# A change to a kernel

A Trainium2 kernel in raw Bass. Each change is traced through the code before it is run; then its result is given, and at the end why.

## The inputs

From the reference program:

~~~python
D_MODEL = 1024
BATCH = 1
SEQ = 512
DEPTH = 2
CHUNK = 64
Q_BLOCK = 128
N_HEADS = 4
HEAD_DIM = 128
BRANCH_W = N_HEADS * HEAD_DIM
RET_DK = HEAD_DIM
RET_DV = HEAD_DIM
GLA_DK = HEAD_DIM // 2
GLA_DV = HEAD_DIM
GLA_LOWRANK = 16
GLA_TAU = 16.0
FOX_D = HEAD_DIM
N_BRANCH = 3
D_FF = 2816
CONV_W = 3
ROPE_BASE = 10000.0
EPS = 1e-6
IN_SPLITS = (
    N_HEADS * RET_DK, N_HEADS * RET_DK, N_HEADS * RET_DV, N_HEADS * RET_DV,
    N_HEADS * GLA_DK, N_HEADS * GLA_DK, N_HEADS * GLA_DV, GLA_LOWRANK, N_HEADS * GLA_DV,
    N_HEADS * FOX_D, N_HEADS * FOX_D, N_HEADS * FOX_D, N_HEADS,
)
IN_W = sum(IN_SPLITS)
F32 = jnp.float32
N_MIXERS = 2
POOL_WINDOWS = (2, 4, 8, 16)
N_POOL_GROUPS = len(POOL_WINDOWS)
POOL_GROUP_DIM = D_MODEL // N_POOL_GROUPS
HEAD_DIM_2 = 64
N_HEADS_2 = D_MODEL // HEAD_DIM_2
D_ATTN = N_HEADS_2 * HEAD_DIM_2
ATTN_PATTERNS = ((128, 1), (512, 4), (2048, 16))
N_ATTN_GROUPS = len(ATTN_PATTERNS)
ROPE_THETA = 10000.0
NEG_INF = -1e30
def setup_inputs(seed=0):
    out = dict(first_inputs(seed))
    for name, value in second_inputs(seed + 1).items():
        if name != "x":
            out[name + "_2"] = value
    return out
def setup_inputs(seed=0):
    import zlib
    import numpy as np
    out = dict(_drawn_inputs(seed))
    spreads = {}
    factors = {'norm1_g': 4.917,
     'norm2_g': 5.738,
     'b_gla_a': 6.53,
     'b_fox_f': 6.911,
     'ret_norm_g': 8.0,
     'gla_norm_g': 8.0,
     'q_norm_g': 8.0,
     'k_norm_g': 8.0,
     'b_mg': 8.0,
     'b_conv': 8.0,
     'norm_mix_2': 8.0,
     'norm_ffn_2': 8.0,
     'pool_scale_2': 8.0,
     'attn_w_qkv_2': 3.392,
     'attn_w_out_2': 3.322}
    for name, (base, spread) in spreads.items():
        noise = np.random.default_rng([zlib.crc32(name.encode()), seed]).standard_normal(out[name].shape)
        drawn = base * np.exp(spread * noise) if base else spread * noise
        out[name] = jnp.asarray(drawn.astype(out[name].dtype))
    for name, factor in factors.items():
        out[name] = (out[name] * factor).astype(out[name].dtype)
    return out
~~~

## The kernel

This version passes the check below. Parts that the changes do not touch are left out, as marked.

~~~python
from contextlib import ExitStack
from itertools import chain
import concourse.bass as bass
import numpy as np
from concourse import mybir
F32 = mybir.dt.float32
F32R = mybir.dt.float32r
ALU = mybir.AluOpType
ACT = mybir.ActivationFunctionType
AXX = mybir.AxisListType.X
S = 512
D = 1024
# ... lines 13 to 104 left out
    def up(self, *keys):
        self.n += self.step
        for key in keys:
            key = key if isinstance(key, tuple) else (key,)
            if self.sure:
                assert self.table[key] == self.n, (self.sem, key)
            else:
                assert key not in self.table, key
            self.table[key] = self.n
        return self.sem, self.step
    def at(self, *key):
        if self.sure:
            return self.sem, self.table[key]
        return self.sem, 1
# ... lines 119 to 123 left out
    def wait_ge(self, *waits):
        for w in waits:
            if w is None:
                continue
            sem, value = w
            if self.met.get(id(sem), 0) < value:
                self.met[id(sem)] = value
                self.e.wait_ge(sem, value)
# ... lines 132 to 136 left out
class Marks:
    def __init__(self, sem):
        self.const = Mark(sem("const_set"))
        self.dense = Mark(sem("dense_product"))
        self.attn = Mark(sem("attention_product"))
# ... lines 142 to 146 left out
        self.aattn = Mark(sem("act_attention"))
        self.anorm = Mark(sem("act_norm"))
        self.vtake = Mark(sem("dve_evicted"))
        self.vattn = Mark(sem("dve_attention"))
# ... lines 151 to 170 left out
        self.I, self.T, self.out, self.m, self.raw, self.t, self.bank = I, T, out, marks, raw, t, bank
# ... lines 172 to 186 left out
        self.e, self.q, self.K, self.m, self.t, self.bank, self.I = e, Waits(e), K, K.m, K.t, K.bank, K.I
# ... lines 188 to 232 left out
    P.half_left = False
    for l in range(DEPTH):
        P.layer_begins(l)
        P.order = BIG4
# ... lines 237 to 240 left out
        P.order = ["b0", "b1"]
        weave(P.ret_attention(l), beside(P.fox_inputs(l), ada, 16))
        P.order = BIG3
# ... lines 244 to 250 left out
        P.order = BIG4
# ... lines 252 to 264 left out
        P.order = BIG3
    P.order = BIG4
# ... lines 267 to 277 left out
    P.order = BIG4
# ... lines 279 to 287 left out
class TensorSteps(Steps):
    def __init__(self, e, K):
        super().__init__(e, K)
        self.free = {b: None for b in K.bank}
# ... lines 292 to 327 left out
        self.free[b] = freed()
# ... lines 329 to 383 left out
    def head_rows(self, parts, ready, keys):
        e, q, ident = self.e, self.q, self.t["ident"]
        q.wait_ge(*ready, *[self.free[b] for b, _, _ in parts])
        for j in range(4):
            for b, r, row in parts:
                c = 32 * r + j
                r = slice(32 * r, 32 * r + 32)
                mm = e.matmul(self.bank[b][:, j * 128:j * 128 + 128], bc(ident[r, c:c + 1], 128), row[r, :], start=True,
                              stop=True)
        mm.then_inc(*self.m.stat.up(*keys))
    def spread(self, cols, b, ready, key, n=4):
        e, q = self.e, self.q
        q.wait_ge(ready, self.free[b])
        for r in range(n):
            mm = e.transpose(self.bank[b][:, r * 128:r * 128 + 128], bc(cols[:, r:r + 1], 128), self.t["ident"][:, :])
        mm.then_inc(*self.m.stat.up(key))
    def sums(self, nid, hf):
# ... lines 401 to 403 left out
        q.wait_ge(m.vnorm.at("ss", nid, 6, part_of(nid, 6, hf)), m.anorm.at("sq", nid, 7, part_of(nid, 7, hf)),
# ... lines 405 to 410 left out
        self.free[b] = m.anorm.at("sd", nid, hf)
# ... lines 412 to 422 left out
    def startup(self):
        e, q, m, t = self.e, self.q, self.m, self.t
        q.wait_ge(m.const.at("eps"))
        for j, n in ((4, 56), (0, 117), (1, 66), (2, 117), (3, 66)):
            b = ("s0", "s1")[j % 2]
            q.wait_ge(self.free[b], *[p.at(0) for p in m.par], m.con.at(0))
            e.transpose(self.bank[b][:, 0:n], t["PST"][0:n, j, :], t["ident"][0:n, 0:n]).then_inc(*m.stat.up(("par", j)))
# ... lines 430 to 435 left out
    def ada_row(self, i, b, gs=range(4)):
        e, q, m, t = self.e, self.q, self.m, self.t
        out = self.bank[b]
        q.wait_ge(m.anorm.at("ca"), self.free[b])
# ... lines 440 to 459 left out
        self.free[b] = m.vnorm.at("mod", 0, i)
    def first_sums(self):
        e, q, m, t = self.e, self.q, self.m, self.t
        st = self.bank["t1"]
        q.wait_ge(m.vnorm.at("ss", 0, 6, "w"), m.anorm.at("sq", 0, 7, "w"), self.free["t1"])
# ... lines 465 to 469 left out
        self.free["t1"] = m.anorm.at("sd", 0, 1)
# ... lines 471 to 519 left out
        self.free[b] = m.vnorm.at("mod", l, q_)
    def turn_x(self, ks):
        e, q, m, t = self.e, self.q, self.m, self.t
        for k in ks:
# ... lines 524 to 526 left out
            for r in range(4):
                mm = e.transpose(self.bank[b][:, r * 128:r * 128 + 128], t["XS"][:, r, k * 128:k * 128 + 128],
                                 t["ident"][:, :])
            mm.then_inc(*m.stat.up(("x", k)))
            self.free[b] = (m.vnorm if k % 2 else m.anorm).at("x", k)
# ... lines 532 to 545 left out
        e, q, m, t, bank, free = self.e, self.q, self.m, self.t, self.bank, self.free
# ... lines 547 to 581 left out
    def fox_inputs(self, l):
        m, t, bank = self.m, self.t, self.bank
# ... lines 584 to 590 left out
        for i in range(8):
            key = ("fq", l, i) if i < 4 else ("fk", l, i - 4)
# ... lines 593 to 611 left out
    def fox_norm(self, l):
        m, t = self.m, self.t
        for h in range(4):
            if h % 2 == 0:
# ... lines 616 to 621 left out
                for i in (h, 4 + h, 1 + h, 5 + h):
                    self.free[HEAD_BANKS[2 * (i % 2) + i // 4]] = m.vattn.at("fn", l, i)
            yield None
    def fox_attention(self, l):
        e, q, m, t, bank, free = self.e, self.q, self.m, self.t, self.bank, self.free
        steps = [(h, i) for h in range(4) for i in range(4)]
        def bias(h):
            q.wait_ge(m.vtake.at("cum", l), m.room.at("fbr", l), m.vnorm.at("bothR"), free["o"])
            e.matmul(bank["o"][:, :], bc(t["bothR"][64:128, h:h + 1], 128), t["FBR"][64:128, :], start=True,
                     stop=True).then_inc(*m.attn.up(("fc", l, h)))
            free["o"] = m.aattn.at("fc", l, h)
        def score(n):
            h, i = steps[n]
# ... lines 635 to 643 stand in the diff
            h, i = steps[n]
            b = f"t{n % 2}"
            q.wait_ge(m.vattn.at("fp", l, n), free[b])
            for j in range(i + 1):
                mm = e.transpose(bank[b][:, j * 128:j * 128 + 128], t["foxP"][:, n % 3, j * 128:j * 128 + 128],
                                 t["ident"][:, :])
            mm.then_inc(*m.attn.up(("ft", l, n)))
            free[b] = m.aattn.at("ft", l, n)
        def value(h):
            q.wait_ge(m.aattn.at("ft", l, 4 * h + 3), *[m.atake.at("fv", l, c, u) for c in range(2) for u in range(2)],
# ... lines 654 to 682 left out
        e, q, m, t, bank, free = self.e, self.q, self.m, self.t, self.bank, self.free
# ... lines 684 to 695 left out
        e, q, m, t, bank, free = self.e, self.q, self.m, self.t, self.bank, self.free
# ... lines 697 to 893 left out
    def attn_inputs(self):
# ... lines 895 to 899 left out
        def turn_values():
            for p in turned:
                b = self.take_bank(("avr", p))
                q.wait_ge(m.atake.at("avt", p), self.free[b])
                for n in range(4):
                    c = slice(n * 128, n * 128 + 128)
                    mm = e.transpose(self.bank[b][:, c], t["aV"][:, c], t["ident"][:, :])
# ... lines 907 to 943 left out
        e, q, m, t, bank, free = self.e, self.q, self.m, self.t, self.bank, self.free
# ... lines 945 to 954 left out
    def attn_turn(self, s):
        e, q, m, t, bank, free = self.e, self.q, self.m, self.t, self.bank, self.free
# ... lines 957 to 959 left out
        for hh in range(2):
            for j in range(nt):
                c = 128 * (hh * nt + j)
                mm = e.transpose(bank[b][:, c:c + 128], t["aP"][:, s % 3, hh, j * 128:j * 128 + 128], t["ident"][:, :])
        mm.then_inc(*m.attn.up(("at", s)))
        free[b] = m.aattn.at("at", s)
    def attn_value(self, s):
        e, q, m, t, bank, free = self.e, self.q, self.m, self.t, self.bank, self.free
# ... lines 968 to 985 left out
    def attn_order(self):
        e, q, m, t, bank, free = self.e, self.q, self.m, self.t, self.bank, self.free
        V = t["aG"]
        q.wait_ge(m.vattn.at("msum", 0), free["t1"])
        for n in range(4):
            for r in range(4):
                mm = e.matmul(bank["t1"][32 * n:32 * n + 32, r:r + 5:4], t["ident"][:, r:128:4], V[:, n:n + 5:4],
# ... lines 993 to 996 left out
        m, free = self.m, self.free
# ... lines 998 to 1002 left out
    def finish(self):
        e, q, m, t, bank, free = self.e, self.q, self.m, self.t, self.bank, self.free
        def turn(r, u):
# ... lines 1006 to 1008 left out
            for k in range(4 * u, 4 * u + 4):
                q.wait_ge(m.vnorm.at("y", 1) if r >= 2 and k == 7 else m.anorm.at("y", k, part_of(8, k, r // 2)))
                mm = e.transpose(bank[b][:, (k % 4) * 128:(k % 4) * 128 + 128], t["X"][:, k, r * 128:r * 128 + 128],
                                 t["ident"][:, :])
            mm.then_inc(*m.stat.up(("turned", i)))
            free[b] = m.anorm.at("row_out", i) if u else m.vnorm.at("row_out", i)
# ... lines 1015 to 1029 left out
class ScalarSteps(Steps):
# ... lines 1031 to 1034 left out
    def split(self, n):
        e, q, m, t, K = self.e, self.q, self.m, self.t, self.K
        while self.split_to <= n and self.split_to <= max(K.chunks, default=-1):
            c = self.split_to
            self.split_to += 1
            if c in K.chunks and K.chunks[c]["split"]:
                w = K.chunks[c]["width"]
                q.wait_ge(*K.loaded(c))
                e.activation(t["hi"][:, c % NSLOT, 0:w], K.raw[:, c % NSLOT, 0:w], ACT.Copy).then_inc(*m.hi.up(c))
# ... lines 1044 to 1080 left out
    def rstd(self, st, n, width, ready, out, key):
        self.q.wait_ge(ready)
        self.e.activation(out, st[:, 0:n], ACT.Sqrt, bias=self.t["eps"][:, 0:1], scale=1.0 / width).then_inc(*key)
    def square(self, nid, d, part, ready):
# ... lines 1085 to 1087 left out
        if d == 0:
            q.wait_ge(m.stat.at("sum", nid - 1, 1) if nid else None)
            e.activation(t["SS"][:, c], t["X"][:, 0, c], ACT.Square).then_inc(*m.anorm.up(("sq", nid, 0, part)))
# ... lines 1091 to 1093 left out
        e.activation(t["SQ"][:, d % 2, c], t["X"][:, d, c], ACT.Square).then_inc(*m.anorm.up(("sq", nid, d, part)))
# ... lines 1095 to 1099 left out
    def weigh(self, nid, d, part):
        t, c = self.t, cols_of(part)
        if nid == 8 and (d, part) != (7, 1):
            self.e.activation(t["X"][:, d, c], t["X"][:, d, c], ACT.Copy,
                              scale=t["PAR"][:, 544 + d:545 + d]).then_inc(*self.m.anorm.up(("y", d, part)))
    def x_norm(self, nid):
        e, q, m, t = self.e, self.q, self.m, self.t
        B = None if nid >= 4 else t["MOD"][:, nid // 2, 24 * (nid % 2):24 * (nid % 2) + 8]
        for hf in range(2):
            b = ("t1", "s1")[hf]
            c = halves_of(hf)
            self.rstd(self.bank[b], 2, D, m.stat.at("sum", nid, hf), t["RS"][:, 2 * hf:2 * hf + 2],
                      m.anorm.up(("sd", nid, hf)))
            yield None
            for k in range(KD):
                q.wait_ge(m.vnorm.at("nt", nid, hf, k))
                if B is None:
                    e.activation(t["HH"][:, k, c], t["NT"][:, k % 4, :], ACT.Copy).then_inc(*m.anorm.up(("hh", nid, hf, k)))
                else:
                    q.wait_ge(m.vnorm.at("mods", nid // 2, nid % 2))
                    e.activation(t["HH"][:, k, c], t["NT"][:, k % 4, :], ACT.Identity,
                                 bias=B[:, k:k + 1]).then_inc(*m.anorm.up(("hh", nid, hf, k)))
                if hf == 0 and k == 3:
                    yield None
            yield None
    def startup(self):
        e, q, m, t = self.e, self.q, self.m, self.t
        q.wait_ge(m.const.at("eps"))
        e.activation(t["RS"][:, 8:9], t["eps"][:, 0:1], ACT.Silu)
# ... lines 1129 to 1136 stand in the diff
            q.wait_ge(m.vnorm.at("nt", 0, 1, k))
            e.activation(t["HH"][:, k, :], t["NT"][:, 2 * (k % 2):2 * (k % 2) + 2, :].rearrange("p h c -> p (h c)"),
                         ACT.Identity, bias=t["MOD"][:, 0, k:k + 1]).then_inc(*m.anorm.up(("hh", 0, 1, k)))
    def prologue(self):
        m, t = self.m, self.t
        self.e.activation(t["RS"][:, 9:10], t["eps"][:, 0:1], ACT.Sqrt)
        self.turn_x(range(8))
        self.split(1)
        self.rstd(self.bank["t1"], 4, D, m.stat.at("sum", 0, 1), t["RS"][:, 0:4], m.anorm.up(("sd", 0, 0), ("sd", 0, 1)))
# ... lines 1146 to 1156 left out
    def turn_x(self, ks):
        e, q, m, t = self.e, self.q, self.m, self.t
        for k in ks:
            b = ("s0", "s1", "o", "t0")[k % 4]
            if k % 2 == 0:
                q.wait_ge(m.stat.at("x", k))
                e.activation(t["X"][:, k, :], self.bank[b][:, :], ACT.Copy).then_inc(*m.anorm.up(("x", k)))
            self.square(0, k, "w", (m.vnorm if k % 2 else m.anorm).at("x", k))
# ... lines 1165 to 1168 left out
    def rope(self, key, half, scale, tmp, kept, after=None):
# ... lines 1170 to 1172 left out
        for p in range(0, 128, 2 * half):
            for d, s in ((p, p + half), (p + half, p)):
                a = e.activation(tmp[d:d + half, :], out[s:s + half, :], ACT.Copy, scale=scale)
# ... lines 1176 to 1181 left out
    def ret_values(self, l, c):
        e, q, m, t = self.e, self.q, self.m, self.t
        def take(u):
# ... lines 1185 to 1188 left out
            e.activation(N, N, ACT.Copy, scale=-1.0 / 128).then_inc(*m.atake.up(("rvm", l, c, u)))
# ... lines 1190 to 1197 left out
        e, q, m, t, bank = self.e, self.q, self.m, self.t, self.bank
# ... lines 1199 to 1209 left out
    def fox_inputs(self, l):
# ... lines 1211 to 1217 left out
        e.activation(FFT[z, :], FFT[z, :], ACT.Exp, scale=-1.0).then_inc(*m.atake.up(("fexp", l)))
        q.wait_ge(m.atake.at("fexp", l))
        e.activation(FFT[z, :], FFT[z, :], ACT.Ln, bias=t["one"][z, 0:1]).then_inc(*m.atake.up(("fln", l)))
        for i in range(8):
            key = ("fq", l, i) if i < 4 else ("fk", l, i - 4)
# ... lines 1223 to 1228 left out
            if i == 2:
                q.wait_ge(m.vtake.at("scan", l), m.room.at("fbr", l))
                e.activation(t["FBR"][z, :], FFR[z, :], ACT.Copy, scale=-1.0).then_inc(*m.atake.up(("cumh", l)))
        for c in range(2):
            def take(u, c=c):
                key = ("fv", l, c, u)
                q.wait_ge(m.dense.at(*key), m.stat.at("fsum", l, 1))
                e.activation(t["fv"][:, 2 * u:2 * u + 2, c * 256:c * 256 + 256],
                             self.bank[self.K.where.get(key, "b0")][:, :].rearrange("p (t c) -> p t c", t=2),
                             ACT.Copy).then_inc(*m.atake.up(key))
# ... lines 1239 to 1245 left out
    def fox_attention(self, l):
        e, q, m, t, bank = self.e, self.q, self.m, self.t, self.bank
        P, PT = t["foxP"], t["foxT"]
        CB = [t["foxC0"], t["foxC1"]]
        steps = [(h, i) for h in range(4) for i in range(4)]
        def bias(h):
            q.wait_ge(m.attn.at("fc", l, h), m.vattn.at("fm", l, 4 * (h - 2) + 3) if h >= 2 else None)
            e.activation(CB[h % 2][:, :], bank["o"][:, :], ACT.Copy).then_inc(*m.aattn.up(("fc", l, h)))
# ... lines 1254 to 1258 left out
        def turned(n):
# ... lines 1260 to 1262 left out
            q.wait_ge(m.attn.at("ft", l, n), m.attn.at("fo", l, h - 2) if h >= 2 else None)
            e.activation(dst, bank[f"t{n % 2}"][:, 0:128 * (i + 1)].rearrange("p (j c) -> p j c", c=128),
                         ACT.Copy).then_inc(*m.aattn.up(("ft", l, n)))
        def value(h):
            q.wait_ge(m.attn.at("fo", l, h))
            e.activation(t["EfH"][:, h, :], bank["o"][:, :], ACT.Copy).then_inc(*m.aattn.up(("ef", l, h)))
# ... lines 1269 to 1280 left out
    def gla_inputs(self, l):
        e, q, m, t = self.e, self.q, self.m, self.t
        def keep_k(u):
            key = ("gk", l, u)
            q.wait_ge(m.dense.at(*key))
            e.activation(t["gk"][:, 2 * u:2 * u + 2, :],
                         self.bank[self.K.where.get(key, "b0")][:, :].rearrange("p (t c) -> p t c", t=2),
                         ACT.Copy).then_inc(*m.atake.up(key))
        yield from self.project_rows(keep_k)
        for c in range(2):
            def keep_v(u, c=c):
                key = ("gv", l, c, u)
                q.wait_ge(m.dense.at(*key))
                e.activation(t["gv"][:, 2 * u:2 * u + 2, c * 256:c * 256 + 256],
                             self.bank[self.K.where.get(key, "b0")][:, :].rearrange("p (t c) -> p t c", t=2),
                             ACT.Copy).then_inc(*m.atake.up(key))
            yield from self.project_rows(keep_v)
        for c in range(2):
# ... lines 1299 to 1301 left out
            e.activation(t["gq"][:, c, :], self.bank[self.K.where.get(key, "b0")][:, :], ACT.Copy,
                         scale=64 ** -0.5).then_inc(*m.atake.up(key))
    def gla_attention(self, l):
        e, q, m, t, bank = self.e, self.q, self.m, self.t, self.bank
# ... lines 1306 to 1310 left out
        for u in range(2):
            q.wait_ge(m.aattn.at("gabs", l, u))
            e.activation(TA[:, u, :], TA[:, u, :], ACT.Exp, scale=-1.0).then_inc(*m.aattn.up(("gexp", l, u)))
# ... lines 1314 to 1318 left out
        for u in range(2):
            q.wait_ge(m.attn.at("gd", l, u))
            e.activation(ED[:, u, :], bank[f"t{u}"][:, :], ACT.Exp, scale=1.0 / 16).then_inc(*m.aattn.up(("gd", l, u)))
        q.wait_ge(m.attn.at("ga", l))
        e.activation(AD[:, 0:16], bank["s0"][:, 0:16], ACT.Exp, scale=1.0 / 16).then_inc(*m.aattn.up(("ga", l)))
# ... lines 1324 to 1339 left out
    def gated(self, l, which):
# ... lines 1341 to 1343 left out
        for h in range(4):
# ... lines 1345 to 1349 left out
            e.activation(EH[:, h, :], G[:, h, :], ACT.Copy).then_inc(*m.atake.up(("gateh", l, which, h)))
    def mixing(self, l, dp, branches):
# ... lines 1352 to 1366 left out
        for d in (2 * dp, 2 * dp + 1) if n == 1 else ():
            q.wait_ge(m.vtake.at("mixed", l, d, 1))
            e.activation(t["MH"][:, d, :], t["MX"][:, d % 2, :], ACT.Copy).then_inc(*m.atake.up(("mh", l, d)))
# ... lines 1370 to 1403 left out
    def ffn_jobs(self, i, j):
        e, q, m, t = self.e, self.q, self.m, self.t
        f, b = j // 2, j // 2 % 2
        CB, PAR = t["CB"], t["PAR"]
        if j % 2:
            q.wait_ge(m.vtake.at("gateup", i, f))
            e.activation(t["FH"][:, f, :], CB[:, b, :], ACT.Copy).then_inc(*m.atake.up(("fh", i, f)))
# ... lines 1411 to 1414 left out
        if i >= 2:
            e.activation(CB[:, b, :], out[:, :], ACT.Silu).then_inc(*m.atake.up(("silu", i, f)))
# ... lines 1417 to 1419 left out
        e.activation(CB[:, b, :], out[:, :], ACT.Identity, scale=PAR[:, w2:w2 + 1],
                     bias=PAR[:, bias:bias + 1]).then_inc(*m.atake.up(("tap", i, f)))
        q.wait_ge(m.vtake.at("conv", i, f))
        e.activation(CB[:, b, :], CB[:, b, :], ACT.Silu).then_inc(*m.atake.up(("silu", i, f)))
    def ffn_up(self, i):
        yield from self.projects(range(2 * KF), (1, 3, 5, 7)[i], lambda j: self.ffn_jobs(i, j))
    def pool_mixer(self):
        e, q, m, t = self.e, self.q, self.m, self.t
        def high(d):
            q.wait_ge(m.vtake.at("mean", d))
            e.activation(t["PH"][:, d, :], self.bank[POOL_BANKS[d % 2]][:, :], ACT.Copy).then_inc(*m.atake.up(("ph", d)))
        def scaled(d):
            q.wait_ge(m.dense.at("z", d))
            e.activation(t["ZH"][:, d, :], self.bank[self.K.where.get(("z", d), "b0")][:, :], ACT.Copy,
                         scale=t["PAR"][:, 552 + d:553 + d]).then_inc(*m.atake.up(("z", d)))
        def take(j):
# ... lines 1436 to 1440 left out
            e.activation(t["U"][:, d % 2, 16:16 + S], self.bank[self.K.where.get(key, "b0")][:, :],
                         ACT.Copy).then_inc(*m.atake.up(key))
# ... lines 1443 to 1462 left out
    def attn_inputs(self):
# ... lines 1464 to 1470 left out
        def keep_rows(u):
            key = ("av", 0, u)
            q.wait_ge(m.dense.at(*key))
            e.activation(t["av"][:, 2 * u:2 * u + 2, 0:256],
                         self.bank[self.K.where.get(key, "b0")][:, :].rearrange("p (t c) -> p t c", t=2),
                         ACT.Copy).then_inc(*m.atake.up(key))
        def keep_tile(p):
            out = self.bank[self.K.where.get(("avt", p), "b0")]
            q.wait_ge(m.dense.at("avt", p), m.attn.at("avr", p - 1) if p > 2 else None)
            if p < 3:
                a = e.activation(t["aV"][:, :], out[:, :], ACT.Copy)
# ... lines 1482 to 1485 left out
        def turn_values():
            for p in turned:
                q.wait_ge(m.attn.at("avr", p))
                e.activation(t["av"][:, :, p * 128:p * 128 + 128],
                             self.bank[self.K.where.get(("avr", p), "b0")][:, :].rearrange("p (t c) -> p t c", t=4),
                             ACT.Copy).then_inc(*m.atake.up(("av", p, 0)))
# ... lines 1492 to 1527 left out
    def attn_heads(self):
        e, q, m, t, bank = self.e, self.q, self.m, self.t, self.bank
        def exp(s):
# ... lines 1531 to 1533 left out
            for hh in range(2):
                c = 4 * (2 * p + hh) + n
                P = t["aP"][:, s % 3, hh, 0:w]
                a = e.activation(P, P, ACT.Exp, scale=-1.0, bias=t["aM"][:, c:c + 1], accum_out=t["aDEN"][:, c:c + 1])
            a.then_inc(*m.aattn.up(("ae", s)))
        def turned(s):
# ... lines 1540 to 1542 left out
            e.activation(t["aPT"][:, c:c + w], bank[f"t{s % 2}"][:, 0:w], ACT.Copy).then_inc(*m.aattn.up(("at", s)))
        def value(s):
            p, n = PAIRS[s]
            if n == 3:
                q.wait_ge(m.attn.at("ao", s))
                e.activation(t["MO"][:, p, :], bank["o"][:, :],
                             ACT.Copy).then_inc(*m.aattn.up(("mo", p)))
# ... lines 1550 to 1567 left out
    def attn_merge(self):
        e, q, m, t = self.e, self.q, self.m, self.t
        for p in range(8):
            q.wait_ge(m.vattn.at("mo", p))
            e.activation(t["YH"][:, p, :], t["aT"][:, p % 2, :], ACT.Copy).then_inc(*m.aattn.up(("yh", p)))
    def finish(self):
        e, q, m, t, bank = self.e, self.q, self.m, self.t, self.bank
        def store(r):
            i = 2 * r + 1
            q.wait_ge(m.stat.at("turned", i), m.vnorm.at("r", 8, r // 2))
            e.activation(t["OT"][:, r, 512:1024], bank[TURN_BANKS[r][1]][:, :], ACT.Copy,
                         scale=t["RS"][:, r:r + 1]).then_inc(*m.anorm.up(("row_out", i)))
# ... lines 1580 to 1593 left out
class VectorSteps(Steps):
# ... lines 1595 to 1626 left out
    def x_update(self, nid, d, part, gate):
# ... lines 1628 to 1632 left out
        if gate is None:
            a = e.tensor_tensor(X[:, d, c], out[:, c], X[:, d, c], ALU.add)
        else:
            a = e.scalar_tensor_tensor(out=X[:, d, c], in0=out[:, c], scalar=gate[:, d:d + 1], in1=X[:, d, c],
                                       op0=ALU.mult, op1=ALU.add)
        a.then_inc(*m.vnorm.up(("x", nid, d, part)))
        self.add_late(nid, d, part)
    def add_late(self, nid, d, part):
        e, q, m, t = self.e, self.q, self.m, self.t
        if self.late is not None:
            dd, pp, before = self.late
            c = cols_of(pp)
            q.wait_ge(m.anorm.at("sq", nid, dd, pp), before)
            e.tensor_tensor(t["SS"][:, c], t["SS"][:, c], t["SQ"][:, dd % 2, c], ALU.add).then_inc(
# ... lines 1647 to 1649 left out
        if d == 0:
            self.summed = m.anorm.at("sq", nid, 0, part)
        elif d < KD - 1:
            self.late = (d, part, self.summed)
    def x_norm(self, nid):
        e, q, m, t = self.e, self.q, self.m, self.t
        X, HH, HL, NT, PAR = t["X"], t["HH"], t["HL"], t["NT"], t["PAR"]
# ... lines 1657 to 1660 left out
        for hf in range(2):
            RS = t["RS"][:, 2 * hf:2 * hf + 2]
            q.wait_ge(m.anorm.at("sd", nid, hf))
# ... lines 1664 to 1667 left out
            for k in range(KD + 1):
# ... lines 1669 to 1673 left out
                if k:
                    j = k - 1
                    q.wait_ge(m.anorm.at("hh", nid, hf, j))
                    if B is None:
                        a = e.tensor_tensor(HL[:, j, c], NT[:, j % 4, :], HH[:, j, c].bitcast(F32), ALU.subtract)
                    else:
                        a = e.scalar_tensor_tensor(out=HL[:, j, c], in0=NT[:, j % 4, :], scalar=B[:, j:j + 1],
                                                   in1=HH[:, j, c].bitcast(F32), op0=ALU.add, op1=ALU.subtract)
# ... lines 1682 to 1685 left out
    def startup(self):
# ... lines 1687 to 1693 left out
        e.tensor_tensor(t["bothR"][:, :], t["ident"][:, 96:100], t["ident"][:, 64:68], ALU.add).then_inc(
            *m.vnorm.up(("bothR",)))
    def ada_add(self, l, q_):
# ... lines 1697 to 1700 left out
        e.tensor_tensor(t["MOD"][:, l, a:z], self.out_of(("col", l, q_))[:, 0:z - a], t["PAR"][:, c + a:c + z],
                        ALU.add).then_inc(*m.vnorm.up(*[("mod", l, r) for r in rows]))
    def first_mods(self, i):
# ... lines 1704 to 1708 left out
        e.tensor_tensor(pairs(t["MOD"][:, 0, 0:16])[:, :, two], pairs(self.out_of(("col", 0, i))[:, 0:4]),
                        pairs(t["PAR"][:, c:c + 16])[:, :, two], ALU.add).then_inc(*m.vnorm.up(("mod", 0, i)))
        q.wait_ge(m.vnorm.at("mod", 0, i))
        e.scalar_tensor_tensor(out=t["NA"][:, 0, two], in0=t["MOD"][:, 0, 8 + 2 * i:10 + 2 * i], scalar=1.0,
                               in1=t["PAR"][:, g:g + 2], op0=ALU.add, op1=ALU.mult).then_inc(
# ... lines 1714 to 1719 left out
    def prologue(self):
# ... lines 1721 to 1724 left out
        q.wait_ge(m.anorm.at("sd", 0, 1))
        e.reciprocal(t["RS"][:, 0:4], t["RS"][:, 0:4]).then_inc(*m.vnorm.up(("r", 0, 0), ("r", 0, 1)))
        self.first_low(2)
    def first_low(self, n):
# ... lines 1729 to 1731 left out
        e.tensor_tensor(t["lo"][:, n, 0:1024], self.K.raw[:, n, 0:1024], t["hi"][:, n, 0:1024].bitcast(F32),
                        ALU.subtract).then_inc(*m.vnorm.up(("lo", n)))
    def first_tiles(self):
# ... lines 1735 to 1743 left out
        def low(k):
            q.wait_ge(m.anorm.at("hh", 0, 1, k))
            e.scalar_tensor_tensor(out=t["HL"][:, k, :], in0=NT[k % 2], scalar=B[:, k:k + 1],
                                   in1=HH[:, k, :].bitcast(F32), op0=ALU.add, op1=ALU.subtract).then_inc(
# ... lines 1748 to 1755 left out
    def ada(self, l, q_):
        e, q, m, t = self.e, self.q, self.m, self.t
        AA, CA = t["AA"], t["CA"]
        for g in range(4):
# ... lines 1760 to 1763 left out
            for k in range(2):
                kk = 2 * g + k
                done = [("ada", l, q_, kk)] + ([("chunk", n)] if k and g < 3 else [])
                if kk == 0:
                    q.wait_ge(m.anorm.at("ca"), m.stat.at("col", 0, 3) if (l, q_) == (0, 4) else
                              m.vnorm.at("ada", *((l, q_ - 1) if q_ else (l - 1, 11)), "s"))
                    a = e.tensor_scalar(AA[:, :], raw[:, 0:512], CA[:, 0:1], None, ALU.mult)
                else:
                    q.wait_ge(m.vnorm.at("ada", l, q_, kk - 1))
                    a = e.scalar_tensor_tensor(out=AA[:, :], in0=raw[:, k * 512:k * 512 + 512], scalar=CA[:, kk:kk + 1],
                                               in1=AA[:, :], op0=ALU.mult, op1=ALU.add)
# ... lines 1775 to 1789 left out
    def ada_sums(self, l, q_, n, room):
# ... lines 1791 to 1796 left out
        e.tensor_reduce(t["AS"][:, 16 * i:16 * i + 16], room.rearrange("p (b i) -> p b i", i=32), AXX, ALU.add).then_inc(
# ... lines 1798 to 1806 left out
    def mods(self, l, which):
# ... lines 1808 to 1811 left out
        e.scalar_tensor_tensor(out=t["NA"][:, 2 * l + which, :], in0=t["MOD"][:, l, s + 8:s + 16], scalar=1.0,
                               in1=t["PAR"][:, c:c + 8], op0=ALU.add, op1=ALU.mult).then_inc(
# ... lines 1814 to 1816 left out
    def rope(self, key, dst, scale, tmp, cos, sin):
        self.rope_cos(key, dst, scale, cos, self.m.cos.at(key[1]), self.m.atake.at(*key))
        self.rope_sin(key, dst, dst, tmp, tmp, sin, self.m.sin.at(key[1]))
    def rope_cos(self, key, dst, scale, cos, table, more):
        self.q.wait_ge(self.m.dense.at(*key), table, more)
        self.e.scalar_tensor_tensor(out=dst, in0=self.out_of(key)[:, :], scalar=scale, in1=cos, op0=ALU.mult,
                                    op1=ALU.mult).then_inc(*self.m.vtake.up(("cosine", *key)))
    def rope_sin(self, key, dst, src, tmp, swapped, sin, table):
# ... lines 1825 to 1828 left out
        e.tensor_tensor(dst, src, swapped, ALU.add).then_inc(*m.vtake.up(key))
# ... lines 1830 to 1836 left out
    def ret_values(self, l, c):
        e, q, m, t = self.e, self.q, self.m, self.t
        def take(u):
# ... lines 1840 to 1842 left out
            e.tensor_reduce(N, self.out_of(key)[:, :].rearrange("p (n c) -> p n c", c=128), AXX,
                            ALU.add).then_inc(*m.vtake.up(("rvs", l, c, u)))
        yield from self.project_rows(take)
    def ret_attention(self, l):
        e, q, m, t, bank = self.e, self.q, self.m, self.t, self.bank
# ... lines 1848 to 1871 left out
    def fox_inputs(self, l):
# ... lines 1873 to 1880 left out
        e.tensor_scalar(FFR[z, :], out[z, :], t["BF"][z, l:l + 1], None, ALU.add).then_inc(*m.vtake.up(("small", l)))
        for i in range(8):
            key = ("fq", l, i) if i < 4 else ("fk", l, i - 4)
# ... lines 1884 to 1888 left out
            if i == 1:
                q.wait_ge(m.atake.at("fln", l), m.vtake.at("small", l))
                e.scalar_tensor_tensor(out=FFT[z, :], in0=FFR[z, :], scalar=0.0, in1=FFT[z, :], op0=ALU.min,
                                       op1=ALU.subtract).then_inc(*m.vtake.up(("logf", l)))
                q.wait_ge(m.vtake.at("logf", l))
                e.tensor_tensor_scan(FFR[z, :], bc(one, S), FFT[z, :], 0.0, ALU.mult, ALU.add).then_inc(
                    *m.vtake.up(("scan", l)))
            if i == 3:
                q.wait_ge(m.atake.at("cumh", l), m.room.at("fbr", l))
                e.scalar_tensor_tensor(out=t["FBR"][64:68, :], in0=FFR[z, :], scalar=-1.0,
                                       in1=t["FBR"][z, :].bitcast(F32), op0=ALU.mult, op1=ALU.subtract).then_inc(
# ... lines 1900 to 1905 left out
    def fox_roots(self, l, k):
        R = self.t["foxR"][:, k, :]
        self.q.wait_ge(self.m.aattn.at("fsd", l, k))
        self.e.reciprocal(R, R).then_inc(*self.m.vattn.up(("fr", l, k)))
    def fox_norm(self, l):
        e, q, m, t, bank = self.e, self.q, self.m, self.t, self.bank
        PAR, GQ = t["PAR"], t["GQ"]
        cq, ck = pcol(l, "q_norm_g"), pcol(l, "k_norm_g")
        e.tensor_scalar(GQ[:, 0:1], PAR[:, cq:cq + 1], 128 ** -0.5, None, ALU.mult).then_inc(*m.vattn.up(("gq", l)))
        for h in range(4):
            for i, dst, col in ((h, t["fq"], GQ[:, 0:1]), (4 + h, t["fk"], PAR[:, ck:ck + 1])):
                b = HEAD_BANKS[2 * (h % 2) + i // 4]
                q.wait_ge(m.stat.at("fspread", l, i), m.vattn.at("gq", l), m.vtake.at(("fq", "fk")[i // 4], l, h))
                e.scalar_tensor_tensor(out=dst[:, h, :], in0=dst[:, h, :], scalar=col, in1=bank[b][:, :], op0=ALU.mult,
                                       op1=ALU.mult).then_inc(*m.vattn.up(("fn", l, i)))
            yield None
    def fox_attention(self, l):
        e, q, m, t, bank = self.e, self.q, self.m, self.t, self.bank
        P, M, R = t["foxP"], t["foxM"], t["foxD"]
        CB = [t["foxC0"], t["foxC1"]]
        steps = [(h, i) for h in range(4) for i in range(4)]
# ... lines 1927 to 1937 stand in the diff
            e.reciprocal(R[:, n:n + 1], R[:, n:n + 1]).then_inc(*m.vattn.up(("frec", l, n)))
            q.wait_ge(m.vattn.at("frec", l, n))
            e.tensor_scalar(P[:, n % 3, 0:w], P[:, n % 3, 0:w], R[:, n:n + 1], None, ALU.mult).then_inc(
                *m.vattn.up(("fp", l, n)))
        def value(h):
# ... lines 1943 to 1951 stand in the diff
                value((n - 6) // 4)
            yield None
    def gla_inputs(self, l):
        yield from self.project_rows(lambda u: None)
        for c in range(2):
            yield from self.project_rows(lambda u: None)
        for c in range(2):
            yield from self.tile()
    def gla_attention(self, l):
        e, q, m, t, bank = self.e, self.q, self.m, self.t, self.bank
        LA, TA, ED, AD, SA, GO = t["LA"], t["TA"], t["ED"], t["AD"], t["SA"], t["GO"]
        yield None
        for u in range(2):
            q.wait_ge(m.aattn.at("gln", l, u))
            e.scalar_tensor_tensor(out=LA[:, u, :], in0=bank[f"s{u}"][:, :], scalar=0.0, in1=TA[:, u, :], op0=ALU.min,
                                   op1=ALU.subtract).then_inc(*m.vattn.up(("la", l, u)))
# ... lines 1968 to 1976 left out
        for p2 in range(2):
            q.wait_ge(m.attn.at("gkv", l, p2), m.aattn.at("ga", l))
            for n in range(8):
                for hh in range(2):
# ... lines 1981 to 1985 left out
                    else:
                        q.wait_ge(m.vattn.at("gs", l, p2, n - 1, hh))
                        a = e.scalar_tensor_tensor(out=SA[r, p2, n, :], in0=SA[r, p2, n - 1, :],
                                                   scalar=AD[r, p2 * 8 + n:p2 * 8 + n + 1], in1=kv, op0=ALU.mult,
                                                   op1=ALU.add)
# ... lines 1991 to 2009 left out
    def gated(self, l, which):
# ... lines 2011 to 2013 left out
        for h in range(4):
# ... lines 2015 to 2018 left out
            e.tensor_tensor(EL[:, h, :], G[:, h, :], EH[:, h, :].bitcast(F32), ALU.subtract).then_inc(
                *m.vtake.up(("gated", l, which, h)))
    def mixing(self, l, dp, branches):
        e, q, m, t = self.e, self.q, self.m, self.t
        SG, MX = t["SG"], t["MX"]
        for n in branches:
# ... lines 2025 to 2027 left out
            for u in range(2):
# ... lines 2029 to 2036 left out
                else:
                    e.tensor_tensor(SG[:, u, :], out[:, :], SG[:, u, :], ALU.mult).then_inc(*m.vtake.up(("br", l, d, n)))
                    q.wait_ge(m.vtake.at("br", l, d, n))
                    e.tensor_tensor(MX[:, u, :], MX[:, u, :], SG[:, u, :], ALU.add).then_inc(
                        *m.vtake.up(("mixed", l, d, n)))
        for d in (2 * dp, 2 * dp + 1) if n == 1 else ():
            q.wait_ge(m.atake.at("mh", l, d))
            e.tensor_tensor(t["ML"][:, d, :], MX[:, d % 2, :], t["MH"][:, d, :].bitcast(F32), ALU.subtract).then_inc(
# ... lines 2045 to 2079 left out
    def ffn_jobs(self, i, j):
        e, q, m, t = self.e, self.q, self.m, self.t
        f, b = j // 2, j // 2 % 2
        CB = t["CB"]
        if j % 2:
            key = ("gateup", i, f)
            q.wait_ge(m.dense.at(*key), m.atake.at("silu", i, f))
            e.tensor_tensor(CB[:, b, :], CB[:, b, :], self.out_of(key)[:, :], ALU.mult).then_inc(*m.vtake.up(key))
            q.wait_ge(m.atake.at("fh", i, f))
            e.tensor_tensor(t["FL"][:, f, :], CB[:, b, :], t["FH"][:, f, :].bitcast(F32), ALU.subtract).then_inc(
                *m.vtake.up(("ff", i, f)))
        elif i < 2:
# ... lines 2092 to 2095 left out
            e.scalar_tensor_tensor(out=CB[:, b, 1:S], in0=out[:, 0:S - 1], scalar=tap(1), in1=CB[:, b, 1:S],
                                   op0=ALU.mult, op1=ALU.add).then_inc(*m.vtake.up(("conv1", i, f)))
            q.wait_ge(m.vtake.at("conv1", i, f))
            e.scalar_tensor_tensor(out=CB[:, b, 2:S], in0=out[:, 0:S - 2], scalar=tap(0), in1=CB[:, b, 2:S],
                                   op0=ALU.mult, op1=ALU.add).then_inc(*m.vtake.up(("conv", i, f)))
    def ffn_up(self, i):
        yield from self.projects(range(2 * KF), (1, 3, 5, 7)[i], lambda j: self.ffn_jobs(i, j))
    def pool_mixer(self):
        e, q, m, t = self.e, self.q, self.m, self.t
        e.memset(t["U"][:, :, 0:16], 0.0).then_inc(*m.vtake.up(("none",)))
        def low(d):
            q.wait_ge(m.atake.at("ph", d))
            e.tensor_tensor(t["PL"][:, d, :], self.bank[POOL_BANKS[d % 2]][:, :], t["PH"][:, d, :].bitcast(F32),
                            ALU.subtract).then_inc(*m.vtake.up(("p", d)))
        def scaled(d):
            q.wait_ge(m.atake.at("z", d))
            e.scalar_tensor_tensor(out=t["ZL"][:, d, :], in0=self.out_of(("z", d))[:, :],
                                   scalar=t["PAR"][:, 552 + d:553 + d], in1=t["ZH"][:, d, :].bitcast(F32),
                                   op0=ALU.mult, op1=ALU.subtract).then_inc(*m.vtake.up(("z", d)))
        def take(j):
# ... lines 2116 to 2121 left out
            q.wait_ge(m.atake.at("pool", d), m.vtake.at("none"),
                      m.vtake.at("p", POOL_IN[j - 2]) if j >= 2 else m.anorm.at("sd", 4, 1))
            e.tensor_tensor_scan(W[:, :], self.out_of(("pool", d))[:, :], U[:, 16 - w:16 - w + S], 0.0, ALU.add,
                                 ALU.subtract).then_inc(*m.vtake.up(("sum", d)))
# ... lines 2126 to 2129 left out
            e.scalar_tensor_tensor(out=W[:, :], in0=W[:, :], scalar=1.0 / w, in1=U[:, 16:16 + S], op0=ALU.mult,
                                   op1=ALU.subtract).then_inc(*m.vtake.up(("mean", d)))
# ... lines 2132 to 2185 left out
    def attn_heads(self):
        e, q, m, t, bank = self.e, self.q, self.m, self.t, self.bank
        M, DEN, R = (t[x] for x in ("aM", "aDEN", "aR"))
# ... lines 2189 to 2191 left out
        def top(s):
# ... lines 2193 to 2195 left out
            for hh in range(2):
                k = 4 * (2 * p + hh) + n
                a = e.tensor_tensor_reduce(t["aP"][:, s % 3, hh, 0:w], bank[f"s{hh}"][:, 0:w],
                                           attn_mask(t, 2 * p + hh, n), 1.0, 3e38, ALU.add, ALU.min, M[:, k:k + 1])
            a.then_inc(*m.vattn.up(("am", s)))
        def scale(s):
# ... lines 2202 to 2206 left out
            for hh in range(2):
                k = 4 * (2 * p + hh) + n
                P = t["aP"][:, s % 3, hh, 0:w]
                a = e.tensor_scalar(P, P, R[:, k:k + 1], None, ALU.mult)
            a.then_inc(*m.vattn.up(("ap", s)))
        for i in range(ATTN_STEPS):
# ... lines 2213 to 2217 left out
            if 1 <= i < 33:
                scale(i - 1)
# ... lines 2220 to 2231 left out
    def lse_top(self, g):
        e, q, m, t = self.e, self.q, self.m, self.t
        V, M, LT = t["aG"], t["aM"], t["aLT"]
# ... lines 2235 to 2237 left out
        e.tensor_reduce(V[:, 8 * g:8 * g + 4], self.lse_view(M, g), AXX, ALU.min).then_inc(*m.vattn.up(("mtop", g)))
        q.wait_ge(m.vattn.at("mtop", g))
        top = V[:, 8 * g:8 * g + 4].unsqueeze(2).to_broadcast([128, 4, h1 - h0])
        e.tensor_tensor(self.lse_view(LT, g), top, self.lse_view(M, g), ALU.subtract).then_inc(*m.vattn.up(("mdiff", g)))
    def lse_sum(self, g):
        e, q, m, t = self.e, self.q, self.m, self.t
        V, DEN, LT = t["aG"], t["aDEN"], t["aLT"]
# ... lines 2245 to 2250 left out
        e.tensor_reduce(V[:, 8 * g + 4:8 * g + 8], self.lse_view(LT, g), AXX, ALU.add).then_inc(*m.vattn.up(("msum", g)))
    def group_views(self):
        W, V = self.t["aL"], self.t["aG"]
# ... lines 2254 to 2256 left out
    def group_tops(self):
# ... lines 2258 to 2262 left out
        e.tensor_tensor(share, W.unsqueeze(1).to_broadcast([128, 3, 4]), tops, ALU.subtract).then_inc(
            *m.vattn.up(("mgap",)))
    def group_shares(self):
# ... lines 2266 to 2270 left out
        e.tensor_reduce(W, share.rearrange("p g n -> p n g"), AXX, ALU.add).then_inc(*m.vattn.up(("mtot",)))
# ... lines 2272 to 2274 left out
        e.tensor_tensor(share, share, W.unsqueeze(1).to_broadcast([128, 3, 4]), ALU.mult).then_inc(
            *m.vattn.up(("mal",)))
    def attn_merge(self):
        e, q, m, t, bank = self.e, self.q, self.m, self.t, self.bank
# ... lines 2279 to 2281 left out
        for p in range(9):
# ... lines 2283 to 2290 left out
            if p:
                q.wait_ge(m.aattn.at("yh", p - 1))
                e.tensor_tensor(t["YL"][:, p - 1, :], F[:, (p - 1) % 2, :], t["YH"][:, p - 1, :].bitcast(F32),
                                ALU.subtract).then_inc(*m.vattn.up(("y", p - 1)))
    def finish(self):
        e, q, m, t, bank = self.e, self.q, self.m, self.t, self.bank
# ... lines 2297 to 2301 left out
        def root(hf):
            RS = t["RS"][:, 2 * hf:2 * hf + 2]
            q.wait_ge(m.anorm.at("sd", 8, hf))
# ... lines 2305 to 2311 left out
        q.wait_ge(m.anorm.at("sq", 8, 7, 1))
# ... lines 2313 to 2319 left out
def pool_program(e, K):
# ... lines 2321 to 2323 left out
    for n, chunk in sorted(K.chunks.items()):
# ... lines 2325 to 2328 left out
        e.tensor_tensor(t["lo"][:, s, 0:w], K.raw[:, s, 0:w], t["hi"][:, s, 0:w].bitcast(F32), ALU.subtract).then_inc(
# ... lines 2330 to 2337 left out
def sync_program(e, K):
# ... lines 2339 to 2341 left out
        before = n - NSLOT
# ... lines 2343 to 2389 left out
    for r in range(4):
        q.wait_ge(m.vnorm.at("row_out", 2 * r), m.anorm.at("row_out", 2 * r + 1))
        e.dma_start(K.out[0, r * 128:r * 128 + 128, :], t["OT"][:, r, :]).then_inc(*m.stored[r].up(0))
    q.wait_ge(*[s.at(0) for s in m.stored])
def places(nc):
    with ExitStack() as ctx:
# ... lines 2396 to 2398 left out
        at = [base]
        t = {}
        def fixed(name, shape, dt=F32):
            n = int(np.prod(shape[1:])) * 4
            t[name] = nc.alloc_sbuf_tensor_at(name, shape, dt, offset=at[0])
            at[0] += (n + 31) // 32 * 32
        fixed("X", [128, 8, S])
        t["OT"] = nc.alloc_sbuf_tensor_at("OT", [128, 4, D], F32, offset=at[0])
        fixed("HH", [128, 8, S], F32R)
        fixed("HL", [128, 8, S], F32R)
        raw = nc.alloc_sbuf_tensor_at("raw", [128, NSLOT, 1024], F32, offset=at[0])
        fixed("lo", [128, NSLOT, 1024], F32R)
        fixed("hi", [128, NSLOT, 1024], F32R)
        fixed("CON", [128, CON_W])
        c = 0
        for name, n in CON:
            t[name] = t["CON"][:, c:c + n]
            c += n
        t["causal"] = t["window"][:, 128:256]
        for name, n in (("PAR", 640), ("ones", 2), ("eps", 2),
                        ("CA", 8), ("RS", 16), ("GQ", 2), ("BF", 2), ("foxM", 16), ("foxD", 16),
# ... lines 2420 to 2427 stand in the diff
        fixed("NA", [128, 4, 8])
        fixed("aG", [128, 24])
        fixed("AA", [128, S])
        fixed("AS", [128, 64])
        big = (at[0] + 127) // 128 * 128
        assert big + 49 * TB <= nc.sbuf_usable_end, big + 49 * TB - nc.sbuf_usable_end
        def area(name, tile, shape, dt=F32):
            t[name] = nc.alloc_sbuf_tensor_at(name, shape, dt, offset=big + int(tile * TB))
            assert big + int(tile * TB) + int(np.prod(shape[1:])) * 4 <= big + 49 * TB, name
        area("SQ", 44, [128, 2, S])
# ... lines 2438 to 2445 left out
        area("fq", 12, [128, 4, S])
        area("fk", 16, [128, 4, S])
# ... lines 2448 to 2456 left out
        area("retS", 28, [128, 4, S])
        area("fqS", 16, [128, 4, S])
        area("fkS", 20, [128, 4, S])
        area("foxR", 32, [128, 2, 128])
        area("retR", 34, [128, 128])
        area("GLR", 46, [128, S])
        area("FBR", 46, [128, S], F32R)
        area("FFR", 47, [128, S])
        area("FFT", 48, [128, S])
        area("foxP", 36, [128, 3, S])
# ... lines 2467 to 2472 stand in the diff
        area("SA", 36, [128, 2, 8, 128])
        area("GO", 20, [128, 4, S])
        area("ErH", 12, [128, 4, S], F32R)
        area("ErL", 16, [128, 4, S], F32R)
        area("EgH", 0, [128, 4, S], F32R)
        area("EgL", 4, [128, 4, S], F32R)
        area("LA", 36, [128, 2, S])
        area("TA", 38, [128, 2, S])
        area("ED", 41, [128, 2, S])
        area("glaS", 41, [128, 4, S])
# ... lines 2483 to 2490 left out
        area("CB", 44, [128, 2, S])
# ... lines 2492 to 2509 left out
        bank = {b: ctx.enter_context(nc.psum_tensor(b, [128, S], F32))
                for b in ("b0", "b1", "b2", "s0", "s1", "t0", "t1", "o")}
        return ctx.pop_all(), t, raw, bank
def build(nc, I, T, out):
    stack, t, raw, bank = places(nc)
# ... lines 2515 to 2568 left out
~~~

## The check

Each version is built for the chip and then run in the instruction-level simulator with its race detector on. The run must end, and the outputs must be finite and agree with the reference within bounds. A version can fail by a data race, a semaphore race, a deadlock, NaN or inf, wrong values, a read of memory that it has not written, or a refusal by the build. The simulator fills memory that was never written with NaN and refuses most reads of bytes that still belong to an earlier tile.

## Change 1, to the kernel above

~~~diff
--- before.py
+++ after.py
@@ -635,9 +635,8 @@
             b = f"s{n % 2}"
             w = 128 * (i + 1)
             o = bank[b]
-            q.wait_ge(m.vattn.at("fn", l, h), m.vattn.at("fn", l, 4 + h), free[b], m.anorm.at("causalR"))
-            e.matmul(o[:, 0:w], t["fq"][:, h, i * 128:w], t["fk"][:, h, 0:w], start=True, stop=False)
-            e.matmul(o[:, i * 128:w], t["identR"][:, :], t["causalR"][:, :], start=False,
+            q.wait_ge(m.vattn.at("fn", l, h), m.vattn.at("fn", l, 4 + h), free[b])
+            e.matmul(o[:, 0:w], t["fq"][:, h, i * 128:w], t["fk"][:, h, 0:w], start=True,
                      stop=True).then_inc(*m.attn.up(("fs", l, n)))
             free[b] = m.vattn.at("fm", l, n)
         def turn(n):
@@ -1129,8 +1128,6 @@
         q.wait_ge(m.vnorm.at("par", 4))
         e.activation(t["CA"][:, :], t["PAR"][:, 512 + 48:512 + 56], ACT.Silu).then_inc(*m.anorm.up(("ca",)))
         q.wait_ge(m.con.at(0))
-        e.activation(t["identR"][:, :], t["ident"], ACT.Copy).then_inc(*m.anorm.up(("identR",)))
-        e.activation(t["causalR"][:, :], t["causal"], ACT.Copy, scale=-1.0).then_inc(*m.anorm.up(("causalR",)))
     def high(self, ks):
         e, q, m, t = self.e, self.q, self.m, self.t
         for k in ks:
@@ -1927,11 +1924,25 @@
         def top(n):
             h, i = steps[n]
             w = 128 * (i + 1)
-            q.wait_ge(m.attn.at("fs", l, n), m.aattn.at("fc", l, h), m.attn.at("ft", l, n - 3) if n >= 3 else None)
-            e.tensor_tensor_reduce(P[:, n % 3, 0:w], bank[f"s{n % 2}"][:, 0:w], CB[h % 2][:, 0:w], 1.0, -3e38, ALU.add,
-                                   ALU.max, M[:, n:n + 1]).then_inc(*m.vattn.up(("fm", l, n)))
+            d = w - 128
+            q.wait_ge(m.attn.at("fs", l, n), m.vattn.at("fcm", l, h), m.attn.at("ft", l, n - 3) if n >= 3 else None)
+            if i:
+                e.tensor_tensor_reduce(P[:, n % 3, 0:d], bank[f"s{n % 2}"][:, 0:d], CB[h % 2][:, 0:d], 1.0, -3e38, ALU.add,
+                                       ALU.max, t["foxM2"][:, n:n + 1]).then_inc(*m.vattn.up(("fmo", l, n)))
+            e.tensor_tensor_reduce(P[:, n % 3, d:w], bank[f"s{n % 2}"][:, d:w], t["foxCM"][:, h % 2, d:w], 1.0, -3e38,
+                                   ALU.add, ALU.max, M[:, n:n + 1]).then_inc(*m.vattn.up(("fm", l, n)))
             q.wait_ge(m.vattn.at("fm", l, n))
+            if i:
+                e.tensor_tensor(M[:, n:n + 1], M[:, n:n + 1], t["foxM2"][:, n:n + 1], ALU.max).then_inc(
+                    *m.vattn.up(("fmax", l, n)))
+                q.wait_ge(m.vattn.at("fmax", l, n))
             e.tensor_scalar(M[:, n:n + 1], M[:, n:n + 1], -1.0, None, ALU.mult).then_inc(*m.vattn.up(("fneg", l, n)))
+        def masked(h):
+            q.wait_ge(m.aattn.at("fc", l, h))
+            e.tensor_tensor(t["foxCM"][:, h % 2, :].rearrange("p (b c) -> p b c", b=4),
+                            CB[h % 2][:, :].rearrange("p (b c) -> p b c", b=4),
+                            t["causal"].unsqueeze(1).to_broadcast([128, 4, 128]), ALU.subtract).then_inc(
+                *m.vattn.up(("fcm", l, h)))
         def scale(n):
             w = 128 * (steps[n][1] + 1)
             q.wait_ge(m.aattn.at("fe", l, n))
@@ -1943,9 +1954,12 @@
             q.wait_ge(m.aattn.at("ef", l, h))
             e.tensor_tensor(t["EfL"][:, h, :], bank["o"][:, :], t["EfH"][:, h, :].bitcast(F32), ALU.subtract).then_inc(
                 *m.vattn.up(("ef", l, h)))
+        masked(0)
         for n in range(19):
             if n < 16:
                 top(n)
+            if n in (1, 8, 12):
+                masked((n + 3) // 4 if n > 1 else 1)
             if 1 <= n <= 16:
                 scale(n - 1)
             if n >= 6 and n % 4 == 2:
@@ -2420,8 +2434,7 @@
                         ("AD", 16), ("RVM", 16), ("aM", 64), ("aLT", 64), ("aDEN", 64), ("aR", 64), ("aL", 16)):
             fixed(name, [128, n])
         fixed("WA", [128, 256])
-        fixed("identR", [128, 128], F32R)
-        fixed("causalR", [128, 128], F32R)
+        fixed("foxM2", [128, 16])
         fixed("bothR", [128, 4], F32R)
         t["one"] = t["ones"]
         fixed("MOD", [128, 2, 48])
@@ -2467,6 +2480,7 @@
         area("foxT", 39, [128, 7 * S])
         area("foxC0", 31, [128, S])
         area("foxC1", 35, [128, S])
+        area("foxCM", 8, [128, 2, S])
         area("gk", 0, [128, 4, 256])
         area("gv", 2, [128, 4, S])
         area("gq", 6, [128, 2, S])
~~~

### Trace

1. The diff, hunk by hunk.
   - PE `score`: drops the `anorm` wait on `causalR` and the second matmul into `o[:, i*128:w]`. The first becomes `start=True, stop=True` and carries the `fs` increment (banks s0/s1).
   - ACT `startup`: drops the two copies to `identR` and `causalR` and their two `anorm` increments.
   - DVE `top`: splits one reduce into an off-diagonal part (`foxM2`, key `fmo`) and a diagonal part (`foxCM`, key `fm`), then a max (`fmax`). The wait on `aattn` `fc` becomes a wait on `vattn` `fcm`.
   - DVE `masked(h)`: new; reads `CB` and `causal`, writes `foxCM[:, h % 2]`, raises `fcm`.
   - DVE loop: calls `masked(0)` first, then `masked` at n in (1, 8, 12).
   - Fixed space: 2 x 512 bytes per partition leave, 64 enter.
   - Area: `foxCM`, [128, 2, 512], at tile 8.

2. PE hunk. Does one matmul leave the diagonal block correctly accumulated? Before, `start=True, stop=False` over 0:w was followed by an identity product adding `-causal` to columns i*128:w. Now one matmul overwrites 0:w and completes the group. For n=0, w=128; for n=7 (h=1, i=3), w=512, 2048 bytes, one bank; for n=15, w=512 in s1. `fs` is attached to the matmul that completes the data. The bank guard stays: `free[b] = m.vattn.at("fm", l, n)`. `fm` is raised by the diagonal reduce, the second of the two bank reads. `vattn` is a count, so reaching its `fm` value includes the preceding `fmo` increment; both reads are over before the PE refills the bank. Closed.

3. Removed ACT copies. The printed user of `identR` and `causalR` was the removed matmul, and the printed wait was the removed `causalR` wait. `anorm` is numbered through `up`, so two fewer increments renumber later entries through the table. Uses in left-out lines cannot be judged.

4. Arithmetic. The old diagonal was qk + (-causal) + CB; the new one is qk + (CB - causal), because `masked` subtracts `causal`, broadcast over four blocks, from `CB`. For n=6 (h=1, i=2), w=384 and d=256: the first reduce covers 0:256, the second 256:384 with `foxCM[:, 1, 256:384]`. Their union is the old range. For i=0, d=0 and only the second runs. The maximum is then max(M, foxM2), as before apart from rounding.

5. Operand legality. Each reduce has one PSUM input (bank s0/s1) and one SBUF input. The Trainium skill's page on PSUM allows a VectorE instruction at most one tensor input from PSUM, so this holds. `masked` has two SBUF inputs, both starting at partition 0, so no quadrant mismatch arises. `foxM2` columns 0..15 fit [128, 16]; columns for i=0 are neither written nor read. `causal` comes from `CON`, as it did for the removed ACT copy.

6. Same-engine hazards in `top`. The max reads `foxM2` and `M` after `q.wait_ge(m.vattn.at("fm", l, n))`; the count includes `fmo`, so both are finished. The negation follows a wait on `fmax`. For i=0 it follows `fm` directly. Closed.

7. Who writes `foxCM` before its reads? Each `top(n)` now waits for `m.vattn.at("fcm", l, h)`, an increment that only `masked(h)` on this same DVE queue can make. The loop by hand:
   - Before the loop: `masked(0)` is issued and waits for `aattn` `fc` of head 0. That comes from ACT `bias(0)`, which for h < 2 needs only the PE's `fc`.
   - n=0: `top(0)`, h=0, waits for fcm 0, already issued. Good.
   - n=1: `top(1)`, then `masked(1)`, then `scale(0)`. 
   - n=4: `top(4)`, h=1, waits for fcm 1, issued at n=1. Good.
   - n=7: `top(7)`, still h=1. Good.
   - n=8: steps[8] = (2, 0), so h=2. `top(8)` is first in the body: `if n < 16: top(n)`. It waits for fcm 2. The call `masked((8 + 3) // 4)` = `masked(2)` stands after it, under `if n in (1, 8, 12)`.

8. Can the wait at n=8 be dropped or met otherwise? `Mark.at` returns `self.table[key]`, the count at which `fcm` 2 is raised. That lies beyond every increment issued before `top(8)`, since `up` numbers in program order. `Waits.wait_ge` skips a wait only when an equal or higher value was already waited for on that semaphore; earlier `vattn` waits on this queue were for smaller counts already issued. So the wait is emitted. It needs the increment of an instruction behind it on the same in-order DVE queue. The Trainium skill's overview of the architecture gives each engine its own instruction stream, with semaphores joining them; nothing lets `masked(2)` pass the wait ahead of it. The remaining `vattn` increments belong to later DVE instructions too. No printed line on another engine raises `vattn`.

9. Consequence elsewhere. PE `score(8)` writes s0 and raises `fs`; its bank then waits for `fm` 8, which never comes. ACT and PE stop on `vattn` values beyond it. The chain is closed by the DVE alone, whatever the other engines do. At n=12 the same happens again: `top(12)`, h=3, waits for `masked(3)`, placed after it.

10. Is anything met before n=8? `foxCM` occupies tiles 8 and 9 of `big`. The printed neighbours are `gq` (6 to 7), `EgL` (4 to 7), and `fq` and `ErH` (12 to 15). Several areas in the left-out lines, such as `fv`, `EfH` and `EfL`, have unseen places, so an overlap is possible and cannot be decided. Reuse of slot 0 by `masked(2)` would follow `top(3)` on the same queue, and `CB[0]` is rewritten only after ACT waits for `fm` 3, by which time `masked(0)` has finished. Space shrinks by 960 bytes per partition in the fixed part; `foxCM` lies within the 49 tiles.

11. Weighing. The arithmetic, bank handling and new scratch check out on the printed lines. An overlap at tile 8 is only possible. The wait of `top(8)` on `fcm` 2, raised by an instruction placed behind it, is certain on every schedule at the first layer. The forecast is that the run stops there with all engines waiting.

Verdict before the run: it deadlocks (chance of passing: 2 in 100).

### Result

The version deadlocked.

~~~text
DeadlockException: Deadlock detected!
simulate(): machine quiescent with 41 timeline(s) still parked — deadlock:
  core 0 I-17689: parked on SemWait { wait: SyncWait { sync_type: semaphore, id: 111, ant_name: Some("dve_attention"), wait_mode: sem_ge_imm, wait_value: Some(84), wait_reg: None }, receive_overhead_ns: 7 }
  core 0 I-21233: parked on SemWait { wait: SyncWait { sync_type: semaphore, id: 111, ant_name: Some("dve_attention"), wait_mode: sem_ge_imm, wait_value: Some(83), wait_reg: None }, receive_overhead_ns: 8 }
[cut]
~~~

## Trying a fix

Steps 7 and 8 found it: I-17689 waits for 84 on dve_attention, consistent with `fcm` 2, and I-21233 for 83, consistent with `fneg` 8 just before it. The rest of the message is cut. The repair must issue `masked(2)` before `top(8)` and `masked(3)` before `top(12)`.

~~~diff
--- before.py
+++ after.py
@@ -1957,8 +1957,10 @@
         masked(0)
         for n in range(19):
+            if n in (8, 12):
+                masked(n // 4)
             if n < 16:
                 top(n)
-            if n in (1, 8, 12):
-                masked((n + 3) // 4 if n > 1 else 1)
+            if n == 1:
+                masked(1)
             if 1 <= n <= 16:
                 scale(n - 1)
~~~

`masked(2)` and `masked(3)` now wait for `fc` where the original `top(8)` and `top(12)` did, so no new cross-engine order is asked for. `top(3)` and `top(7)` have finished with the `foxCM` slots by their `fm` waits. `masked(1)` stays where the run already passed it. The remaining risk is tile 8: a left-out area may share it and be live in the later heads, which the deadlock would have hidden. A pass is more likely than not. Chance of passing: 70 in 100.

The patched version passed the check.

The run confirms that `masked(2)` and `masked(3)`, issued ahead of `top(8)` and `top(12)`, end the hang, and that no overlap at tile 8, if there is one, causes a failure that the check finds; the patched version was not run on a chip. The patch cures the fault and keeps the whole change. `top(8)` and `top(12)` again come behind a wait for their head's `fc`, as before the change, so no order is added.

## Why change 1 failed

An in-order queue must not wait for a count that an instruction behind the wait on that queue has to raise. The Trainium skill calls the VectorE queue strict FIFO, so a chip would hang as well. Before the change `top` waited for `fc` on `aattn`, which ACT raises on its own queue. For head 2 ACT's printed `bias` itself waits on the DVE only for `fm` 3, which `top(3)` raises ahead of `top(8)`, and the version before the change passed, so that wait needed nothing from behind it on the DVE queue.

The trace in hindsight. The forecast was right, and steps 7 and 8 decided it. The second case of step 9, `top(12)` ahead of `masked(3)`, follows from the code but was not run, since n=8 stops first.

Steps 3 and 10 left doubts that rested on left-out lines: other uses of `causalR` or `identR`, and an overlap at tile 8. The patch changes nothing in either respect and the patched version passed, so both close as far as the simulator checks them; this settles nothing about a chip.

To carry over. When a new in-queue producer feeds a wait on the same engine's semaphore, find the first loop trip that uses each new index and check that the producer is issued before that trip's wait, not later in the same body.
